# A change to a kernel

A Trainium2 kernel in raw Bass. Each change is traced through the code before it is run; then its result is given, and at the end why.

## The inputs

From the reference program:

~~~python
D_MODEL = 1024
BATCH = 1
SEQ = 512
DEPTH = 2
DEC_BATCH = 8
DEC_SEQ = 8
PAST_LEN = 2048
PAGE_SIZE = 128
HEAD_DIM = 64
N_MIXERS = 4
H_A = D_MODEL // (N_MIXERS * HEAD_DIM)
H_B = D_MODEL // (N_MIXERS * HEAD_DIM)
H_C = D_MODEL // (N_MIXERS * HEAD_DIM)
H_D = D_MODEL // (N_MIXERS * HEAD_DIM)
MIX_WIDTH = (H_A + H_B + H_C + H_D) * HEAD_DIM
DK_B = HEAD_DIM // 2
GLA_RANK = 16
GLA_TAU = 16.0
CHUNK = 64
Q_BLOCK = 128
ROPE_THETA = 500000.0
ROPE_DIMS = HEAD_DIM // 4
DILATIONS = ((128, 1), (512, 4), (2048, 16))
MAX_WINDOW = 2048
SB_BIAS_INIT = -6.0
D_FF = 2 * D_MODEL
EPS = 1e-6
PROJ_SIZES = (
    H_A * HEAD_DIM, H_A * HEAD_DIM, H_A * HEAD_DIM, H_A, H_A, H_A * HEAD_DIM,
    H_B * DK_B, H_B * DK_B, H_B * HEAD_DIM, H_B * HEAD_DIM, GLA_RANK,
    H_C * HEAD_DIM, H_C * HEAD_DIM, H_C * HEAD_DIM,
    H_D * HEAD_DIM, H_D * HEAD_DIM, H_D * HEAD_DIM,
)
N_IN = sum(PROJ_SIZES)
kernel_name = "hybrid_mlstm_gla_dilated_stickbreak_decoder_step"
~~~

The reference program's inputs, by name, type and shape:

~~~text
x_prompt: float32 [1, 512, 1024]
x_sample: float32 [8, 8, 1024]
cache_sb_k: float32 [2, 160, 128, 4, 64]
cache_sb_v: float32 [2, 160, 128, 4, 64]
page_table: int32 [8, 16]
cache_win_k: float32 [2, 8, 2048, 4, 64]
cache_win_v: float32 [2, 8, 2048, 4, 64]
state_mlstm_c: float32 [2, 8, 4, 64, 64]
state_mlstm_n: float32 [2, 8, 4, 64]
state_mlstm_m: float32 [2, 8, 4]
state_gla_s: float32 [2, 8, 4, 32, 64]
g_ffn1_pre: float32 [2, 1024]
w_ffn1_in: float32 [2, 1024, 4096]
w_ffn1_out: float32 [2, 2048, 1024]
g_ffn1_post: float32 [2, 1024]
g_mix_pre: float32 [2, 1024]
w_in: float32 [2, 1024, 3352]
b_ig: float32 [2, 4]
b_fg: float32 [2, 4]
g_head_a: float32 [2, 256]
w_gla_a2: float32 [2, 16, 128]
b_gla_a: float32 [2, 128]
g_head_b: float32 [2, 256]
b_sb: float32 [2, 4]
w_out: float32 [2, 1024, 1024]
g_mix_post: float32 [2, 1024]
g_ffn2_pre: float32 [2, 1024]
w_ffn2_in: float32 [2, 1024, 4096]
w_ffn2_out: float32 [2, 2048, 1024]
g_ffn2_post: float32 [2, 1024]
~~~

## The kernel

This version passes the check below. Parts that the changes do not touch are left out, as marked.

~~~python
from contextlib import ExitStack, contextmanager
import numpy as np
import concourse.bass as bass
from concourse import mybir
ALU = mybir.AluOpType
ACT = mybir.ActivationFunctionType
AX = mybir.AxisListType
F32 = mybir.dt.float32
I32 = mybir.dt.int32
F32R = mybir.dt.float32r
D_MODEL = 1024
SEQ = 512
DEPTH = 2
DEC_BATCH = 8
DEC_SEQ = 8
# ... lines 16 to 21 left out
DK_B = HD // 2
# ... lines 23 to 25 left out
D_FF = 2 * D_MODEL
EPS = 1e-6
ROPE_HALF = HD // 8
THETA = 500000.0
DILATIONS = ((128, 1), (512, 4), (2048, 16))
NEG = -1e30
P = 128
KC = D_MODEL // P
W4 = H * HD
NS = DEC_BATCH * DEC_SEQ
NT = SEQ + NS
PT_TILES = SEQ // P
TILES = PT_TILES + 1
ROWS = [P] * PT_TILES + [NS]
HALF = NT // 2
FF = D_FF // P
# ... lines 42 to 51 left out
def tok(t):
    return slice(t * P, t * P + ROWS[t])
PARTS = ((slice(0, P), slice(0, PT_TILES)), (slice(0, NS), slice(PT_TILES, TILES)))
def constants():
# ... lines 56 to 108 left out
    inv = np.float32(THETA) ** (-np.arange(ROPE_HALF, dtype=f) / np.float32(ROPE_HALF))
    pos = np.concatenate([np.arange(SEQ), PAST_LEN + np.arange(NS) % DEC_SEQ, np.zeros(P - NS)]).astype(f)
    ang = (pos[:, None] * inv[None, :].astype(f)).astype(f)
# ... lines 112 to 114 left out
RESIDENT = ("ident",)
@contextmanager
def stage(nc, name, sems):
    with ExitStack() as st:
        S = dict(**{s: st.enter_context(nc.semaphore(f"{name}_{s}")) for s in sems.split()})
        st2 = ExitStack()
        def sb(n, shape, dt=F32):
            return st.enter_context(nc.sbuf_tensor(f"{name}_{n}", shape, dt))
        with st2:
            block = st2.enter_context(nc.Block())
            yield S, sb, block
        nums = sorted(s.num for s in S.values())
        while nums:
            run = 1
            while run < len(nums) and nums[run] == nums[0] + run:
                run += 1
            nc.all_engine_barrier(sems_to_clear=range(nums[0], nums[0] + run))
            nums = nums[run:]
def stepper(eng, sem):
    n = [0]
    def step(ins):
        n[0] += 1
        ins.then_inc(sem, 1)
# ... lines 138 to 143 left out
SLOT = 2048
def split_products(pe, out, stat_hi, stat_lo, mov_hi, mov_lo, start, stop):
    pe.matmul(out, stat_hi, mov_hi, start=start, stop=False, skip_group_check=True)
    pe.matmul(out, stat_hi, mov_lo, start=False, stop=False, skip_group_check=True)
    return pe.matmul(out, stat_lo, mov_hi, start=False, stop=stop, skip_group_check=True)
WEIGHT_SEMS = "raw_loaded0 raw_loaded1 w_hi w_lo chunk_done "
def weight_buffers(sb, raw=None):
    return dict(raw=raw if raw is not None else sb("w_raw", [P, 2, SLOT]),
                hi=sb("w_hi", [P, 2, SLOT], F32R), lo=sb("w_lo", [P, 2, SLOT], F32R))
# ... lines 153 to 156 left out
def split_scalar(act, S, W, slot, n, turn, reused):
    act.wait_ge(raw_sem(S, slot), 32 * turn + 32)
    if reused:
        act.wait_ge(S["chunk_done"], n - 1)
    act.activation(W["hi"][:, slot], W["raw"][:, slot], ACT.Copy).then_inc(S["w_hi"], 1)
def split_vector(dve, S, W, slot, n):
# ... lines 163 to 192 stand in the diff
    dve.wait_ge(S["pre_gain_loaded"], 16)
# ... lines 194 to 201 stand in the diff
            for half in range(2):
# ... lines 203 to 208 stand in the diff
        for half in range(2):
            if t >= 2:
                pe.wait_ge(S["h_lo"], 2 * (t - 2) + half + 1)
            for c in range(4):
                mm = pe.transpose(E["ps"][:, 2 * (t % 2) + half, c * r:(c + 1) * r],
                                  B["normed"][:r, t % 2, (4 * half + c) * P:(4 * half + c + 1) * P],
# ... lines 215 to 221 stand in the diff
    wv = w[bass.ds(l, 1)].rearrange("o (k p) n -> p (o k) n", p=P)
    for q, (h, k) in enumerate(post_chunks(nk)):
        n = base + q
        if n >= 2:
            weight_room(sp, S, n)
        dst = W["raw"][:, n % 2].rearrange("p (k n) -> p k n", k=4)
        for i in range(0, 4, 2):
            sp.dma_start(dst[:, i:i + 2], wv[:, k + i:k + i + 2, h * 512:(h + 1) * 512]).then_inc(
                raw_sem(S, n % 2), 16)
def post_tensor(pe, E, S, W, a_hi, a_lo, nk, base):
    for q, (h, k) in enumerate(post_chunks(nk)):
# ... lines 233 to 310 stand in the diff
        w_v = w_in[bass.ds(l, 1)].rearrange("o (c p) (b f) -> p b (o c) f", p=P, b=2)
        @block.sync
        def _(sp):
            sp.dma_start(B["gain"][:], layer_row(g_pre, l)).then_inc(S["pre_gain_loaded"], 16)
            def load(slot, n):
                dst = W["raw"][:, slot].rearrange("p (b c f) -> p b c f", b=2, c=KC)
                for b in range(2):
                    sp.dma_start(dst[:, b], w_v[:, b, :, bass.ds(n * P, P)]).then_inc(raw_sem(S, slot), 16)
            load(0, 0)
            load(1, 1)
            with sp.Fori(1, FF // 2) as i:
                for slot in range(2):
                    weight_room(sp, S, 2 * i + slot)
                    load(slot, 2 * i + slot)
            sp.wait_ge(S["normed"], TILES)
            sp.dma_start(B["gain"][:], layer_row(g_post, l)).then_inc(S["post_gain_loaded"], 16)
            post_sync(sp, S, W, w_out, l, FF, FF)
        @block.tensor
        def _(pe):
            pre_tensor(pe, E, S, B)
            def two_chunks(i, first):
                for slot in range(2):
                    n = 2 * i + slot
                    pe.wait_ge(S["w_lo"], n + 1)
                    hi, lo = (W[x][:, slot].rearrange("p (b c f) -> p b c f", b=2, c=KC) for x in ("hi", "lo"))
                    for half in range(2):
# ... lines 337 to 340 left out
                        for b in range(2):
                            for c in range(KC):
                                mm = split_products(pe, E["ps"][:, 2 * k + b, 0:HALF], hi[:, b, c], lo[:, b, c],
                                                    B["hi"][:, c, hs], B["lo"][:, c, hs], c == 0, c == KC - 1)
# ... lines 345 to 348 left out
            with pe.Fori(1, FF // 2) as i:
                two_chunks(i, False)
            pe.wait_ge(S["a_lo"], 2 * FF)
            post_tensor(pe, E, S, W, a_hi, a_lo, FF, FF)
        def a_part(x, i, k):
# ... lines 354 to 362 stand in the diff
                        k = 2 * slot + half
                        if half == 0:
                            act.wait_ge(S["unit_done"], 2 * i + slot + 1)
                        else:
                            act.wait_ge(S["chunk_done"], 2 * i + slot + 1)
                        if not first:
                            act.wait_ge(S["a_lo"], 4 * i + k - 3)
                        act.activation(gate[:, k, :], E["ps"][:, 2 * k, 0:HALF], ACT.Silu).then_inc(S["silu_done"], 1)
                        act.wait_ge(S["a_done"], 4 * i + k + 1)
                        act.activation(a_part(a_hi, i, k), gate[:, k, :], ACT.Copy).then_inc(S["a_hi"], 1)
                    split_scalar(act, S, W, slot, 2 * i + slot + 2, i + 1, True)
# ... lines 374 to 385 stand in the diff
                        k = 2 * slot + half
                        dve.wait_ge(S["silu_done"], 4 * i + k + 1)
                        dve.tensor_tensor(gate[:, k, :], gate[:, k, :], E["ps"][:, 2 * k + 1, 0:HALF],
                                          ALU.mult).then_inc(S["a_done"], 1)
                        dve.wait_ge(S["a_hi"], 4 * i + k + 1)
# ... lines 391 to 397 stand in the diff
    ("turned", ((0, COL["dq"], 2 * W4),)),
    ("rows", ((0, COL["ak"], 2 * W4),)),
    ("rows", ((0, COL["ao"], W4), (W4, COL["cv"], W4))),
    ("rows", ((0, COL["bv"], 2 * W4),)),
# ... lines 402 to 404 left out
AQ, AK, BQ, BK, DQ, DK = 0, 2, 4, 5, 6, 8
GATE_I, GATE_F, LOWRANK = 0, 32, 64
GATE_ROWS = LOWRANK + RANK
QK_SCALE = HD ** -0.5
def project(nc, E, M, l, g_pre, w_in, O):
    sems = PRE_SEMS + WEIGHT_SEMS + "unit_done act_out dve_out ones_set stored"
# ... lines 411 to 417 stand in the diff
        for b, (kind, parts) in enumerate(BLOCKS):
            if kind == "turned":
                width = sum(n for _, _, n in parts)
                units += [(b, kind, m, half) for m in range(width // P) for half in range(2)]
# ... lines 422 to 426 left out
        numbers = [[n for n, u in enumerate(units) if u[0] == b] for b in range(len(BLOCKS))]
        chunks = 2 * len(BLOCKS)
        @block.sync
        def _(sp):
            sp.dma_start(B["gain"][:], layer_row(g_pre, l)).then_inc(S["pre_gain_loaded"], 16)
            for b, (kind, parts) in enumerate(BLOCKS):
                for hc in range(2):
# ... lines 434 to 436 left out
                    dst = W["raw"][:, hc].rearrange("p (c f) -> p c f", c=KH)
# ... lines 438 to 466 left out
        def _(pe):
            pre_tensor(pe, E, S, B)
            for n in range(chunks):
                b, hc = n // 2, n % 2
                pe.wait_ge(S["w_lo"], n + 1)
                hi, lo = (W[x][:, hc].rearrange("p (c f) -> p c f", c=KH) for x in ("hi", "lo"))
                for u in numbers[b]:
# ... lines 474 to 477 left out
                    for c in range(KH):
                        cc = KH * hc + c
                        if kind == "rows":
                            out = E["ps"][:ROWS[m], u % 8, 0:512]
                            ops = (B["hi"][:, cc, tok(m)], B["lo"][:, cc, tok(m)], hi[:, c, :], lo[:, c, :])
                        else:
# ... lines 484 to 487 left out
                            ops = (hi[:, c, cols], lo[:, c, cols], B["hi"][:, cc, hs], B["lo"][:, cc, hs])
                        mm = split_products(pe, out, *ops, cc == 0, cc == KC - 1)
# ... lines 490 to 498 left out
        def copies(n):
# ... lines 500 to 502 left out
            if kind == "turned":
                tile = first_tile[b] + m
                scale = {AK: QK_SCALE, AK + 1: QK_SCALE, BQ: DK_B ** -0.5, DQ: QK_SCALE, DQ + 1: QK_SCALE}.get(tile, 1.0)
                return [(M["TR"][:, tile, hs], bank[:, 0:HALF], scale)]
            if kind == "gates":
                return [(M["gates"][:, hs], bank[:GATE_ROWS, 0:HALF], 1.0)]
            r = ROWS[m]
            lo, hi = bank[:r, 0:W4], bank[:r, W4:512]
            if b == 3:
                return [(M["KA"][:r, m, :], lo, QK_SCALE),
                        (M["VA"][:r, m, :, 0:HD], hi.rearrange("p (h d) -> p h d", h=H), 1.0)]
            if b == 4:
                return [(M["AO"][:r, m, :], lo, 1.0), (M["CV"][:r, m, :], hi, 1.0)]
            whole = {5: M["BVG"], 6: M["CQK"], 7: M["DKV"]}[b]
# ... lines 517 to 526 stand in the diff
                    act.wait_ge(S["chunk_done"], n - 1)
                    act.activation(W["hi"][:, n % 2], W["raw"][:, n % 2], ACT.Copy).then_inc(S["w_hi"], 1)
                if n % 2 == 1:
                    for u in numbers[(n - 2) // 2]:
                        if u % 2 == 0:
                            unit_wait(act, u)
                            for out, src, scale in copies(u):
                                ins = act.activation(out, src, ACT.Copy, scale=scale)
                            ins.then_inc(S["act_out"], 1)
# ... lines 536 to 544 stand in the diff
                if n % 2 == 1:
                    for u in numbers[(n - 2) // 2]:
                        if u % 2 == 1:
                            unit_wait(dve, u)
                            for out, src, scale in copies(u):
                                if scale == 1.0:
                                    ins = dve.tensor_copy(out, src)
                                else:
                                    ins = dve.tensor_scalar(out, src, scale, None, ALU.mult)
                            ins.then_inc(S["dve_out"], 1)
HEAD_SEMS = "squared ssq_done root_done root_inv_done head_scaled head_gated head_turned head_out "
def head_vector(dve, S, B, h, gate):
    n = len(PARTS)
    for rs, ts in PARTS:
        dve.tensor_tensor(B["sq"][rs, ts], h[rs, ts], h[rs, ts], ALU.mult).then_inc(S["squared"], 1)
    dve.wait_ge(S["squared"], n)
    for rs, ts in PARTS:
        dve.tensor_reduce(B["ssq"][rs, ts, :], B["sq"][rs, ts].rearrange("p t (h d) -> p t h d", h=H), AX.X,
                          ALU.add).then_inc(S["ssq_done"], 1)
    dve.wait_ge(S["root_done"], n)
    for rs, ts in PARTS:
        dve.reciprocal(B["ssq"][rs, ts, :], B["ssq"][rs, ts, :]).then_inc(S["root_inv_done"], 1)
    dve.wait_ge(S["root_inv_done"], n)
    for rs, ts in PARTS:
        hv = h[rs, ts].rearrange("p t (h d) -> p t h d", h=H)
        dve.tensor_tensor(hv, hv, B["ssq"][rs, ts, :].unsqueeze(3).to_broadcast(list(hv.shape)),
                          ALU.mult).then_inc(S["head_scaled"], 1)
    dve.wait_ge(S["head_scaled"], n)
    for rs, ts in PARTS:
        dve.tensor_tensor(h[rs, ts], h[rs, ts], gate[rs, ts], ALU.mult).then_inc(S["head_gated"], 1)
def head_scalar_root(act, E, S, B):
    act.wait_ge(S["ssq_done"], len(PARTS))
    for rs, ts in PARTS:
        act.activation(B["ssq"][rs, ts, :], B["ssq"][rs, ts, :], ACT.Sqrt, bias=E["eps"][rs, 0:1],
                       scale=1.0 / HD).then_inc(S["root_done"], 1)
def head_tensor(pe, E, S, h, bank):
    pe.wait_ge(S["head_gated"], len(PARTS))
    for t, r in enumerate(ROWS):
        for pair in range(2):
# ... lines 584 to 586 left out
            pe.transpose(E["ps"][:, bank + n % 2, 0:r], h[:r, t, pair * P:(pair + 1) * P],
                         E["ident"][:r, :r]).then_inc(S["head_turned"], 1)
def head_scalar_out(act, E, M, S, chunk, bank):
    for t, r in enumerate(ROWS):
        for pair in range(2):
            n = 2 * t + pair
            act.wait_ge(S["head_turned"], n + 1)
            act.activation(M["mixT"][:, chunk + pair, tok(t)], E["ps"][:, bank + n % 2, 0:r], ACT.Copy).then_inc(S["head_out"], 1)
def head_buffers(sb):
    return dict(sq=sb("sq", [P, TILES, W4]), ssq=sb("ssq", [P, TILES, H]))
def mlstm(nc, E, M, l, I, O, C):
    sems = HEAD_SEMS + ("consts state bias gains dve_step act_step pe_step dve_to_act act_to_dve dve_to_pe "
# ... lines 599 to 602 left out
    with stage(nc, "ml", sems) as (S, sb, block):
# ... lines 604 to 616 left out
        gain = sb("gain", [P, W4])
# ... lines 618 to 647 left out
        ps = E["ps"]
        first = SEQ
        last = SEQ + DEC_SEQ - 1
# ... lines 651 to 653 left out
        def _(sp):
# ... lines 655 to 658 left out
            sp.dma_start(b_i[:], layer_col(I["b_ig"], l)).then_inc(S["bias"], 16)
            sp.dma_start(b_f[GATE_F:GATE_F + H, :], layer_col(I["b_fg"], l)).then_inc(S["bias"], 16)
            with nc.allow_non_contiguous_dma(reason="32 stabilisers"):
                sp.dma_start(m0[:], I["state_mlstm_m"][bass.ds(l, 1)].rearrange("o r h -> h (o r)")).then_inc(S["bias"], 16)
            sp.dma_start(gain[:], layer_row(I["g_head_a"], l)).then_inc(S["gains"], 16)
# ... lines 664 to 674 left out
            with nc.allow_non_contiguous_dma(reason="the last stabilisers"):
                sp.dma_start(O["p_mlstm_m"][bass.ds(l, 1)].rearrange("o b h -> h (o b)"), m[:, SEQ - 1:SEQ]).then_inc(S["stored"], 16)
                sp.dma_start(O["s_mlstm_m"][bass.ds(l, 1)].rearrange("o r h -> h (o r)"),
                             m[:, last:NT:DEC_SEQ]).then_inc(S["stored"], 16)
# ... lines 679 to 735 left out
                    step(dve.tensor_tensor(qd[j * HD:(j + 1) * HD, h, :], M["TR"][o:o + HD, AQ + h // 2, SEQ:NT],
                                           ps[j * HD:(j + 1) * HD, 6, h * NS:(h + 1) * NS], ALU.mult))
# ... lines 738 to 783 left out
        def _(act):
# ... lines 785 to 795 left out
            for u, (h, c) in enumerate(units):
# ... lines 797 to 800 left out
                act.activation(ex[:r, u % 2, 0:w], ps[:r, u % 2, 0:w], ACT.Exp,
                               bias=cols[:r, 0, c, h:h + 1]).then_inc(S["weights_done"], 1)
# ... lines 803 to 817 left out
        def _(pe):
# ... lines 819 to 833 left out
            def scores(u):
                h, c = units[u]
                r, w, o = ROWS[c], width(c), (h % 2) * HD
                qs = queries(c)
# ... lines 838 to 894 left out
def gla(nc, E, M, l, I, O, C):
# ... lines 896 to 900 left out
    with stage(nc, "gl", sems) as (S, sb, block):
# ... lines 902 to 910 left out
        bias = sb("bias", [P, 1])
        gain = sb("gain", [P, W4])
# ... lines 913 to 925 left out
        kk = sb("kk", [P, NT])
# ... lines 927 to 933 left out
        ps = E["ps"]
# ... lines 935 to 938 left out
        def _(sp):
            for dst, n in ((keep, "keep_b"), (mask, "gla_mask"), (s_mask, "s_gla_mask"), (head, "gla_head"),
                           (head_cols, "gla_cols"), (req_tok, "request_tokens"), (tok_req, "token_request")):
                sp.dma_start(dst[:], C[n]).then_inc(S["consts"], 16)
            sp.dma_start(w2[:], I["w_gla_a2"][bass.ds(l, 1)].rearrange("o r n -> (o r) n")).then_inc(S["params"], 16)
            sp.dma_start(bias[:], layer_col(I["b_gla_a"], l)).then_inc(S["params"], 16)
            sp.dma_start(gain[:], layer_row(I["g_head_b"], l)).then_inc(S["params"], 16)
            sp.wait_ge(S["cleared"], 2)
            for h in range(H):
                sp.dma_start(s_state[h * DK_B:(h + 1) * DK_B, :, h * HD:(h + 1) * HD],
                             I["state_gla_s"][bass.ds(l, 1), :, h].rearrange("o r d e -> d (o r) e")).then_inc(S["states"], 16)
            n = 0
            sp.wait_ge(S["state_new"], NCH)
            for h in range(H):
                sp.dma_start(O["p_gla_s"][bass.ds(l, 1), 0, h].rearrange("o d e -> (o d) e"),
                             state[h * DK_B:(h + 1) * DK_B, NCH, h * HD:(h + 1) * HD]).then_inc(S["stored"], 16)
            sp.wait_ge(S["s_state_new"], DEC_BATCH)
            for h in range(H):
                sp.dma_start(O["s_gla_s"][bass.ds(l, 1), :, h].rearrange("o r d e -> d (o r) e"),
                             s_state[h * DK_B:(h + 1) * DK_B, :, h * HD:(h + 1) * HD]).then_inc(S["stored"], 16)
            sp.wait_ge(S["stored"], 16 * 2 * H)
# ... lines 960 to 985 left out
                dve.tensor_tensor(dst[:], M["TR"][:, x, :], e[:], ALU.mult).then_inc(S["factors_ready"], 1)
# ... lines 987 to 1116 left out
def rotary(nc, E, M, l, O, C):
    with stage(nc, "ro", "consts dve_step turned_q turned_k act_out dve_out stored rotated") as (S, sb, block):
# ... lines 1119 to 1122 left out
        def _(sp):
            sp.dma_start(cos[:], C["cos"]).then_inc(S["consts"], 16)
            sp.dma_start(sin[:], C["sin"]).then_inc(S["consts"], 16)
            sp.wait_ge(S["rotated"], 4)
            sp.dma_start(O["p_win_k"][bass.ds(l, 1)].rearrange("o b (t p) h d -> p (o b t) (h d)", p=P),
                         M["CQK"][:, 0:PT_TILES, W4:]).then_inc(S["stored"], 16)
            sp.dma_start(O["s_win_k"][bass.ds(l, 1)].rearrange("o b t h d -> (o b t) (h d)"),
                         M["CQK"][:NS, PT_TILES, W4:]).then_inc(S["stored"], 16)
            sp.wait_ge(S["stored"], 32)
        @block.vector
        def _(dve):
            step = stepper(dve, S["dve_step"])
            dve.wait_ge(S["consts"], 32)
            for rs, ts in PARTS:
                for t in range(ts.start, ts.stop):
# ... lines 1138 to 1140 left out
                    for k, (x, f) in enumerate(((x1, cos), (x2, sin), (x1, sin), (x2, cos))):
                        ins = dve.tensor_tensor(tmp[rs, k, t], x, f[rs, t, :].unsqueeze(1).to_broadcast(shape), ALU.mult)
# ... lines 1143 to 1156 left out
        def _(act):
            for n in range(2 * TILES):
                t, pair = n // 2, n % 2
                act.wait_ge(S["turned_q"], n + 1)
                act.activation(M["CQT"][:, pair, tok(t)], E["ps"][:, n % 2, 0:ROWS[t]], ACT.Copy,
                               scale=QK_SCALE).then_inc(S["act_out"], 1)
        @block.tensor
        def _(pe):
            pe.wait_ge(S["rotated"], 4)
            for n in range(2 * TILES):
                t, pair = n // 2, n % 2
                r = ROWS[t]
                if n >= 2:
                    pe.wait_ge(S["act_out"], n - 1)
                    pe.wait_ge(S["dve_out"], 3 * TILES + n - 1)
                pe.transpose(E["ps"][:, n % 2, 0:r], M["CQK"][:r, t, pair * P:(pair + 1) * P],
                             E["ident"][:r, :r]).then_inc(S["turned_q"], 1)
                pe.transpose(E["ps"][:, 2 + n % 2, 0:r], M["CQK"][:r, t, W4 + pair * P:W4 + (pair + 1) * P],
                             E["ident"][:r, :r]).then_inc(S["turned_k"], 1)
def prompt_attention(nc, E, M, l, kind, qT, kT, v, chunk, I, C):
# ... lines 1177 to 1179 left out
    with stage(nc, "pw" if window else "pd", sems) as (S, sb, block):
        ps = E["ps"]
# ... lines 1182 to 1186 left out
        total = sb("total", [P, H])
        bias = sb("bias", [P, H])
# ... lines 1189 to 1191 left out
        def _(sp):
            sp.dma_start(mask[:], C["win_mask" if window else "strict_mask"]).then_inc(S["consts"], 16)
            if not window:
                sp.dma_start(bias[:], layer_row(I["b_sb"], l)).then_inc(S["consts"], 16)
# ... lines 1196 to 1267 left out
        def _(act):
            for i in range(PT_TILES):
                w = (i + 1) * P
                if window:
                    act.wait_ge(S["negated"], i + 1)
                    for h in range(H):
                        act.activation(z[:, h, 0:w], z[:, h, 0:w], ACT.Exp, bias=mx[:, h:h + 1],
                                       accum_out=total[:, h:h + 1]).then_inc(S["sums_done"], 1)
# ... lines 1276 to 1295 left out
def sample_attention(nc, E, M, l, I, C):
    ps = E["ps"]
# ... lines 1298 to 1311 left out
    NP_ = len(passes)
# ... lines 1313 to 1328 left out
    with stage(nc, "sa", sems) as (S, sb, block):
# ... lines 1330 to 1347 left out
        total = sb("total", [P, NP_])
# ... lines 1349 to 1388 left out
        def _(sp):
            for dst, src in ((new_mask[:, 0], "s_win_new"), (new_mask[:, 1], "s_sb_new"), (head_cols[:], "head_cols"),
                             (gather[:], "gather_rows"), (pair_head[:], "pair_head"), (bias_rows[:], "bias_rows"),
                             (win_mask[:], "s_win_mask")):
                sp.dma_start(dst, C[src]).then_inc(S["consts"], 16)
            sp.dma_start(b[:], layer_col(I["b_sb"], l)).then_inc(S["bias_loaded"], 16)
            nc.disable_value_cache = True
            for n in range(SLOTS):
                load_unit(sp, False, n)
            for n in range(SLOTS):
                load_unit(sp, True, n)
            for what, p in ORDER:
                if what == "gather":
                    continue
                q = passes[p]
                for n in range(q["unit0"], q["unit0"] + len(q["units"])):
                    if n + SLOTS < len(units):
                        sp.wait_ge(S["turned"] if what == "keys" else S["out_units"], n + 1)
                        load_unit(sp, what == "values", n + SLOTS)
            nc.disable_value_cache = False
        @block.tensor
        def _(pe):
# ... lines 1411 to 1435 left out
            def keys(p):
                q = passes[p]
                first, last = q["unit0"], q["unit0"] + len(q["units"])
# ... lines 1439 to 1506 left out
        def _(act):
# ... lines 1508 to 1513 left out
            def weigh(p):
# ... lines 1515 to 1531 left out
                def last():
# ... lines 1533 to 1535 left out
            def keys(p):
                q = passes[p]
                before = spread_over(weigh(p - 1), len(q["units"]), 1) if p >= 1 else {}
                for x in range(len(q["units"])):
# ... lines 1540 to 1544 left out
                    act.activation(kt[:, n % 2, 0, 0:w], ps[:, 2 * (n % 2), 0:w], ACT.Copy).then_inc(S["kt_act"], 1)
# ... lines 1546 to 1549 left out
            def values(p):
# ... lines 1551 to 1555 left out
                def copy(k):
# ... lines 1557 to 1562 left out
                    act.activation(pT[:r, 0, 0:w], ps[:r, 0, 0:w], ACT.Copy).then_inc(S["pt_act"], 1)
# ... lines 1564 to 1571 left out
            for what, p in ORDER:
# ... lines 1573 to 1576 left out
                else:
# ... lines 1578 to 1580 left out
                    act.activation(M["mixT"][:, chunk:chunk + 2, at:at + SG * DEC_SEQ],
                                   ps[:, 7, 0:64].rearrange("p (k t) -> p k t", k=2), ACT.Copy).then_inc(S["out_copied"], 1)
            nc.disable_value_cache = False
        @block.vector
        def _(dve):
            dve.memset(one[:], 1.0).then_inc(S["ones_ready"], 1)
            dve.wait_ge(S["consts"], 16 * 7)
            for p, q in enumerate(passes):
                qT = M["CQT"] if q["window"] else DQT
                for pair in range(2):
                    qv = qT[:, pair, SEQ + 32 * q["g"]:SEQ + 32 * q["g"] + 32].rearrange("p (s q) -> p s q", q=DEC_SEQ)
                    for h in range(H):
                        ins = dve.tensor_scalar(qb[:, p, pair, :, h, :], qv, pair_head[:, pair, h:h + 1], None, ALU.mult)
                        ins.then_inc(S["q_ready"] if h == H - 1 else S["spread"], 1)
# ... lines 1595 to 1599 left out
            def take(p, k):
# ... lines 1601 to 1612 left out
                if q["window"]:
                    ins = dve.tensor_tensor(dst, src, mk, ALU.add)
                elif k == NC:
                    ins = dve.scalar_tensor_tensor(dst, src, bcol[:, 0:1], mk, ALU.add, ALU.add)
                else:
                    ins = dve.tensor_scalar(dst, src, bcol[:, 0:1], None, ALU.add)
                ins.then_inc(S["z_ready"], 1)
            def weigh(p):
# ... lines 1621 to 1623 left out
                def maximum():
# ... lines 1625 to 1627 left out
                    dve.tensor_scalar(mx[:, p:p + 1], mx[:, p:p + 1], -1.0, None, ALU.mult).then_inc(S["negated"], 1)
                def softplus():
                    dve.wait_ge(S["ln_done"], s)
                    dve.scalar_tensor_tensor(fp, zp, 0.0, fp, ALU.max, ALU.add).then_inc(S["f_done"], 1)
                def sums():
                    dve.wait_ge(S["f_done"], s)
                    dve.tensor_tensor_scan(fp[:, ::-1], one[:, 0:1].to_broadcast([P, q["keys"] + NS]), fp[:, ::-1], 0.0,
                                           ALU.mult, ALU.add).then_inc(S["sum_done"], 1)
# ... lines 1636 to 1638 left out
            def keys(p):
                q = passes[p]
                before = spread_over(weigh(p - 1), len(q["units"]), 0 if passes[p - 1]["window"] else 3) if p >= 1 else {}
                for x, (k, j) in enumerate(q["units"]):
                    n = q["unit0"] + x
                    w = units[n][3] * P
                    dve.wait_ge(S["turned"], n + 1)
# ... lines 1646 to 1654 left out
            def values(p):
# ... lines 1656 to 1671 left out
                if q["window"]:
                    dve.wait_ge(S["a_ready"], p + 1)
                    dve.reciprocal(total[:, p:p + 1], total[:, p:p + 1]).then_inc(S["inv_done"], 1)
                    dve.wait_ge(S["inv_done"], q["g"] + 1)
                    dve.scalar_tensor_tensor(rows[:], ps[:, 6, 0:W4], total[:, p:p + 1], head_cols[:], ALU.mult,
                                             ALU.mult).then_inc(S["rows_ready"], 1)
                else:
                    dve.tensor_tensor(rows[:], ps[:, 6, 0:W4], head_cols[:], ALU.mult).then_inc(S["rows_ready"], 1)
# ... lines 1680 to 1684 left out
            dve.tensor_scalar(E["pages"][:], E["pages"][:], N_POOL, None, ALU.add).then_inc(S["pages_moved"], 1)
            dve.wait_ge(S["pages_moved"], 1)
def output(nc, E, M, l, I):
    with stage(nc, "ou", POST_SEMS + WEIGHT_SEMS + "mix_hi mix_lo") as (S, sb, block):
        W = weight_buffers(sb)
# ... lines 1690 to 1699 stand in the diff
            post_sync(sp, S, W, I["w_out"], l, KC, 0)
        @block.tensor
        def _(pe):
            pe.wait_ge(S["mix_lo"], KC)
            post_tensor(pe, E, S, W, hi, lo, KC, 0)
        @block.scalar
        def _(act):
            split_scalar(act, S, W, 0, 0, 0, False)
# ... lines 1708 to 1714 stand in the diff
            split_vector(dve, S, W, 1, 1)
# ... lines 1716 to 1722 stand in the diff
            return ctx.enter_context(nc.sbuf_tensor(n, shape, dt))
        M = dict(
            TR=sb("TR", [P, 10, NT]), gates=sb("gates", [GATE_ROWS, NT]),
            KA=sb("KA", [P, TILES, W4]), VA=sb("VA", [P, TILES, H, HD + 1]), AO=sb("AO", [P, TILES, W4]),
            CV=sb("CV", [P, TILES, W4]), BVG=sb("BVG", [P, TILES, 2 * W4]), CQK=sb("CQK", [P, TILES, 2 * W4]),
            DKV=sb("DKV", [P, TILES, 2 * W4]))
        M["CQT"], M["CKT"] = M["TR"][:, AQ:AQ + 2, :], M["TR"][:, AK:AK + 2, :]
        project(nc, E, M, l, I["g_mix_pre"], I["w_in"], O)
        M["mixT"] = sb("mixT", [P, KC, NT])
# ... lines 1732 to 1734 left out
        DQT, DKT = M["TR"][:, DQ:DQ + 2, :], M["TR"][:, DK:DK + 2, :]
        prompt_attention(nc, E, M, l, "window", M["CQT"], M["CKT"], M["CV"], 4, I, C)
        prompt_attention(nc, E, M, l, "stick", DQT, DKT, M["DKV"][:, :, W4:], 6, I, C)
        sample_attention(nc, E, M, l, I, C)
        output(nc, E, M, l, I)
def program(nc, I, O, C):
    with ExitStack() as ctx:
        def sb(n, shape, dt=F32):
# ... lines 1743 to 1752 stand in the diff
                sp.dma_start(E["x"][:NS, PT_TILES, :], I["x_sample"].rearrange("b t n -> (b t) n")).then_inc(S["loaded"], 16)
                sp.dma_start(E["ident"][:], C["ident"]).then_inc(S["loaded"], 16)
                sp.dma_start(E["pages"][:], I["page_table"].rearrange("(o b) n -> o (b n)", o=1)).then_inc(S["loaded"], 16)
# ... lines 1756 to 1764 stand in the diff
            ffn(nc, E, l, "f2", I["g_ffn2_pre"], I["w_ffn2_in"], I["w_ffn2_out"], I["g_ffn2_post"])
        with stage(nc, "end", "stored") as (S, _sb, block):
            @block.sync
            def _(sp):
                sp.dma_start(O["y_prompt"].rearrange("b (t p) n -> p (b t) n", p=P), E["x"][:, 0:PT_TILES, :]).then_inc(S["stored"], 16)
                sp.dma_start(O["y_sample"].rearrange("b t n -> (b t) n"), E["x"][:NS, PT_TILES, :]).then_inc(S["stored"], 16)
                sp.wait_ge(S["stored"], 32)
# ... lines 1772 to 1776 left out
OUTPUTS = {
    "y_prompt": (1, SEQ, D_MODEL), "y_sample": (DEC_BATCH, DEC_SEQ, D_MODEL),
# ... lines 1779 to 1791 left out
    arrays, I, O, C = {}, {}, {}, {}
# ... lines 1793 to 1795 left out
        I[name] = nc.dram_tensor(f"in_{name}", a.shape, mybir.dt.from_np(a.dtype), kind="ExternalInput").ap()
# ... lines 1797 to 1804 left out
~~~

## The check

Each version is built for the chip and then run in the instruction-level simulator with its race detector on. The run must end, and the outputs must be finite and agree with the reference within bounds. A version can fail by a data race, a semaphore race, a deadlock, NaN or inf, wrong values, a read of memory that it has not written, or a refusal by the build. The simulator fills memory that was never written with NaN and refuses most reads of bytes that still belong to an earlier tile.

## Change 1, to the kernel above

~~~diff
--- before.py
+++ after.py
@@ -163,30 +163,26 @@
     dve.wait_ge(S["w_hi"], n + 1)
     dve.tensor_tensor(W["lo"][:, slot], W["raw"][:, slot], W["hi"][:, slot].bitcast(F32),
                       ALU.subtract).then_inc(S["w_lo"], 1)
-PRE_SEMS = "pre_gain_loaded squares_done rms_done inv_done normed turned h_hi h_lo "
+PRE_SEMS = "pre_gain_loaded rms_done inv_done normed turned h_hi h_lo "
 def pre_buffers(sb, work):
-    return dict(scratch=work[:, 2 * D_MODEL:3 * D_MODEL], gain=sb("gain", [P, D_MODEL]),
-                rms=sb("pre_rms", [P, TILES]), inv=sb("pre_inv", [P, TILES]),
-                normed=work[:, 0:2 * D_MODEL].rearrange("p (s n) -> p s n", s=2),
+    return dict(gain=sb("gain", [P, D_MODEL]), rms=sb("pre_rms", [P, TILES]), inv=sb("pre_inv", [P, TILES]),
+                normed=work.rearrange("p (s n) -> p s n", s=2),
                 hi=sb("h_hi", [P, KC, NT], F32R), lo=sb("h_lo", [P, KC, NT], F32R))
 def pre_view(x, t, half):
     return x[:, 4 * half:4 * half + 4, tok(t)]
 def pre_bank(E, t, half):
     return E["ps"][:, 2 * (t % 2) + half, 0:4 * ROWS[t]].rearrange("p (c r) -> p c r", c=4)
-def pre_scalar(act, E, S, B):
-    for t, r in enumerate(ROWS):
-        if t > 0:
-            act.wait_ge(S["squares_done"], t)
-        act.activation(B["scratch"][:r, :], E["x"][:r, t, :], ACT.Square,
-                       accum_out=E["sumsq"][:r, t:t + 1]).then_inc(S["squares_done"], 1)
-    act.wait_ge(S["squares_done"], TILES)
+WEIGHTS_AFTER = {1: 0, 3: 1}
+def pre_scalar(act, E, S, B, split):
     act.activation(B["rms"][:, :], E["sumsq"][:, :], ACT.Sqrt, bias=E["eps"][:, 0:1],
                    scale=1.0 / D_MODEL).then_inc(S["rms_done"], 1)
     for t in range(TILES):
         for half in range(2):
             act.wait_ge(S["turned"], 2 * t + half + 1)
             act.activation(pre_view(B["hi"], t, half), pre_bank(E, t, half), ACT.Copy).then_inc(S["h_hi"], 1)
-def pre_vector(dve, E, S, B):
+        if t in WEIGHTS_AFTER:
+            split(WEIGHTS_AFTER[t])
+def pre_vector(dve, E, S, W, B):
     dve.wait_ge(S["rms_done"], 1)
     dve.reciprocal(B["inv"][:, :], B["rms"][:, :]).then_inc(S["inv_done"], 1)
     dve.wait_ge(S["inv_done"], 1)
@@ -194,8 +190,8 @@
     for t in range(TILES + 1):
         if t < TILES:
             r = ROWS[t]
-            if t == TILES - 1:
-                dve.wait_ge(S["squares_done"], TILES)
+            if t >= 2:
+                dve.wait_ge(S["turned"], 2 * t - 2)
             dve.scalar_tensor_tensor(B["normed"][:r, t % 2, :], E["x"][:r, t, :], B["inv"][:r, t:t + 1],
                                      B["gain"][:r, :], ALU.mult, ALU.mult).then_inc(S["normed"], 1)
         if t > 0:
@@ -203,6 +199,9 @@
                 dve.wait_ge(S["h_hi"], 2 * (t - 1) + half + 1)
                 dve.tensor_tensor(pre_view(B["lo"], t - 1, half), pre_bank(E, t - 1, half),
                                   pre_view(B["hi"], t - 1, half).bitcast(F32), ALU.subtract).then_inc(S["h_lo"], 1)
+            if t - 1 in WEIGHTS_AFTER:
+                n = WEIGHTS_AFTER[t - 1]
+                split_vector(dve, S, W, n, n)
 def pre_tensor(pe, E, S, B):
     for t, r in enumerate(ROWS):
         pe.wait_ge(S["normed"], t + 1)
@@ -215,7 +214,7 @@
                                   E["ident"][:r, :r])
             mm.then_inc(S["turned"], 1)
     pe.wait_ge(S["h_lo"], 2 * TILES)
-POST_SEMS = "post_gain_loaded half_done y_act y_dve y_squares y_rms y_inv scaled added "
+POST_SEMS = "post_gain_loaded half_done y_squares y_gained y_base y_rms y_inv added x_squares "
 def post_chunks(nk):
     return [(h, k) for h in range(2) for k in range(0, nk, 4)]
 def post_sync(sp, S, W, w, l, nk, base):
@@ -233,78 +232,96 @@
         n = base + q
         pe.wait_ge(S["w_lo"], n + 1)
         hi, lo = (W[x][:, n % 2].rearrange("p (k n) -> p k n", k=4) for x in ("hi", "lo"))
-        for kk in range(4):
-            for t, r in enumerate(ROWS):
-                if h == 1 and k + kk == 0:
-                    pe.wait_ge(S["y_act"] if t % 2 == 0 else S["y_dve"], t // 2 + 1)
-                mm = split_products(pe, E["ps"][:r, t, 0:512], a_hi[:, k + kk, tok(t)], a_lo[:, k + kk, tok(t)],
-                                    hi[:, kk], lo[:, kk], k + kk == 0, k + kk == nk - 1)
-                if k + kk == nk - 1 and t < TILES - 1:
-                    mm.then_inc(S["half_done"], 1)
+        last = k + 4 == nk
+        order = [(kk, t) for t in range(TILES) for kk in range(4)] if last else [
+            (kk, t) for kk in range(4) for t in range(TILES)]
+        for kk, t in order:
+            r = ROWS[t]
+            if h == 1 and k + kk == 0:
+                pe.wait_ge(S["y_squares"], t + 1)
+                pe.wait_ge(S["y_gained"], t + 1)
+            mm = split_products(pe, E["ps"][:r, t, 0:512], a_hi[:, k + kk, tok(t)], a_lo[:, k + kk, tok(t)],
+                                hi[:, kk], lo[:, kk], k + kk == 0, k + kk == nk - 1)
+            if k + kk == nk - 1 and t < TILES - 1:
+                mm.then_inc(S["half_done"], 1)
         mm.then_inc(S["chunk_done"], 1)
-def post_split_scalar(act, S, W, nk, base, h):
-    total = base + len(post_chunks(nk))
+def post_splits(nk, base, h, late):
     per = nk // 4
-    for q in range(h * per, (h + 1) * per):
-        n = base + q + 2
-        if n < total:
-            split_scalar(act, S, W, n % 2, n, n // 2, True)
-def post_split_vector(dve, S, W, nk, base, h):
-    total = base + len(post_chunks(nk))
-    per = nk // 4
-    for q in range(h * per, (h + 1) * per):
-        n = base + q + 2
-        if n < total:
-            split_vector(dve, S, W, n % 2, n)
+    qs = range((h + 1) * per - 1, (h + 1) * per) if late else range(h * per, (h + 1) * per - 1)
+    return [base + q + 2 for q in qs if q + 2 < len(post_chunks(nk))]
 def post_wait(eng, S, h, t, nk, base):
     if t < TILES - 1:
         eng.wait_ge(S["half_done"], (TILES - 1) * h + t + 1)
     else:
         eng.wait_ge(S["chunk_done"], base + (h + 1) * nk // 4)
-def post_scalar(act, E, S, W, y, scratch, rms, nk, base, weight):
+def post_buffers(sb):
+    return dict(squares=sb("y_squares", [P, 2, TILES]), base=sb("y_base", [P, TILES]), rms=sb("y_rms", [P, TILES]),
+                inv=sb("y_inv", [P, TILES]))
+def post_scalar(act, E, S, W, Y, scratch, x_scratch, nk, base):
+    def x_squares(t):
+        r = ROWS[t]
+        act.wait_ge(S["added"], t + 1)
+        if t > 0:
+            act.wait_ge(S["x_squares"], t)
+        act.activation(x_scratch[:r], E["x"][:r, t, :], ACT.Square,
+                       accum_out=E["sumsq"][:r, t:t + 1]).then_inc(S["x_squares"], 1)
     for h in range(2):
-        post_split_scalar(act, S, W, nk, base, h)
-        for t in range(0, TILES, 2):
+        for n in post_splits(nk, base, h, False):
+            split_scalar(act, S, W, n % 2, n, n // 2, True)
+        for t, r in enumerate(ROWS):
             post_wait(act, S, h, t, nk, base)
-            act.activation(y[:ROWS[t], h, t * 512:(t + 1) * 512], E["ps"][:ROWS[t], t, 0:512],
-                           ACT.Copy).then_inc(S["y_act"], 1)
-    act.wait_ge(S["y_act"], 2 * 3)
-    act.wait_ge(S["y_dve"], 2 * 2)
-    for t, r in enumerate(ROWS):
-        if t > 0:
-            act.wait_ge(S["y_squares"], t)
-        act.activation(scratch[:r].rearrange("p (h n) -> p h n", h=2), y[:r, :, t * 512:(t + 1) * 512], ACT.Square,
-                       accum_out=E["sumsq"][:r, t:t + 1]).then_inc(S["y_squares"], 1)
-    act.wait_ge(S["y_squares"], TILES)
-    act.activation(rms[:, :], E["sumsq"][:, :], ACT.Sqrt, bias=E["eps"][:, 1:2] if weight == 0.5 else E["eps"][:, 0:1],
-                   scale=1.0 / D_MODEL / weight ** 2).then_inc(S["y_rms"], 1)
-def post_vector(dve, E, S, W, y, gain, rms, inv, nk, base):
+            if h + t > 0:
+                act.wait_ge(S["y_squares"], TILES * h + t)
+            act.activation(scratch[:r], E["ps"][:r, t, 0:512], ACT.Square,
+                           accum_out=Y["squares"][:r, h, t:t + 1]).then_inc(S["y_squares"], 1)
+            if h == 1:
+                act.wait_ge(S["y_squares"], TILES + t + 1)
+                act.wait_ge(S["y_base"], 1)
+                act.activation(Y["rms"][:r, t:t + 1], Y["squares"][:r, 1, t:t + 1], ACT.Sqrt, bias=Y["base"][:r, t:t + 1],
+                               scale=Y["scale"]).then_inc(S["y_rms"], 1)
+                if t > 0:
+                    x_squares(t - 1)
+        for n in post_splits(nk, base, h, True):
+            split_scalar(act, S, W, n % 2, n, n // 2, True)
+    x_squares(TILES - 1)
+def post_vector(dve, E, S, W, Y, y, gain, nk, base):
     for h in range(2):
-        post_split_vector(dve, S, W, nk, base, h)
-        for t in range(1, TILES, 2):
+        for n in post_splits(nk, base, h, False):
+            split_vector(dve, S, W, n % 2, n)
+        if h == 0:
+            dve.wait_ge(S["post_gain_loaded"], 16)
+        for t, r in enumerate(ROWS):
             post_wait(dve, S, h, t, nk, base)
-            dve.tensor_copy(y[:ROWS[t], h, t * 512:(t + 1) * 512], E["ps"][:ROWS[t], t, 0:512]).then_inc(S["y_dve"], 1)
-    dve.wait_ge(S["y_rms"], 1)
-    dve.reciprocal(inv[:, :], rms[:, :]).then_inc(S["y_inv"], 1)
-    dve.wait_ge(S["y_inv"], 1)
-    dve.wait_ge(S["post_gain_loaded"], 16)
-    for t, r in enumerate(ROWS):
-        yt = y[:r, :, t * 512:(t + 1) * 512]
-        dve.scalar_tensor_tensor(yt, yt, inv[:r, t:t + 1], gain[:r, :].rearrange("p (h n) -> p h n", h=2),
-                                 ALU.mult, ALU.mult).then_inc(S["scaled"], 1)
-    for t, r in enumerate(ROWS):
-        dve.wait_ge(S["scaled"], t + 1)
-        xt = E["x"][:r, t, :].rearrange("p (h n) -> p h n", h=2)
-        dve.tensor_tensor(xt, xt, y[:r, :, t * 512:(t + 1) * 512], ALU.add).then_inc(S["added"], 1)
+            dve.tensor_tensor(y[:r, h, t * 512:(t + 1) * 512], E["ps"][:r, t, 0:512], gain[:r, h * 512:(h + 1) * 512],
+                              ALU.mult).then_inc(S["y_gained"], 1)
+            if h == 1:
+                dve.wait_ge(S["y_rms"], t + 1)
+                dve.reciprocal(Y["inv"][:r, t:t + 1], Y["rms"][:r, t:t + 1]).then_inc(S["y_inv"], 1)
+                dve.wait_ge(S["y_inv"], t + 1)
+                dve.wait_ge(S["y_gained"], TILES + t + 1)
+                xt = E["x"][:r, t, :].rearrange("p (h n) -> p h n", h=2)
+                dve.scalar_tensor_tensor(xt, y[:r, :, t * 512:(t + 1) * 512], Y["inv"][:r, t:t + 1], xt,
+                                         ALU.mult, ALU.add).then_inc(S["added"], 1)
+        if h == 0:
+            dve.wait_ge(S["y_squares"], TILES)
+            for t, r in enumerate(ROWS):
+                ins = dve.tensor_scalar(Y["base"][:r, t:t + 1], Y["squares"][:r, 0, t:t + 1], Y["scale"], Y["eps"],
+                                        ALU.mult, ALU.add)
+            ins.then_inc(S["y_base"], 1)
+        for n in post_splits(nk, base, h, True):
+            split_vector(dve, S, W, n % 2, n)
 def ffn(nc, E, l, name, g_pre, w_in, w_out, g_post):
     sems = PRE_SEMS + POST_SEMS + WEIGHT_SEMS + "unit_done silu_done a_done a_hi a_lo"
     WORK = 3 * D_MODEL
     with stage(nc, name, sems) as (S, sb, block):
         room = sb("room", [P, WORK + 2 * SLOT])
-        B = pre_buffers(sb, room[:, 0:WORK])
+        B = pre_buffers(sb, room[:, 0:2 * D_MODEL])
+        Y = post_buffers(sb)
+        Y["scale"], Y["eps"] = 4.0 / D_MODEL, 4.0 * EPS
         W = weight_buffers(sb, room[:, WORK:].rearrange("p (s n) -> p s n", s=2))
         y = room[:, 0:2 * WORK].rearrange("p (h n) -> p h n", h=2)
-        y_scratch = room[:, WORK + TILES * 512:WORK + TILES * 512 + D_MODEL]
+        y_scratch = room[:, TILES * 512:WORK]
+        x_scratch = room[:, WORK + TILES * 512:WORK + TILES * 512 + D_MODEL]
         a_hi = sb("a_hi", [P, FF, NT], F32R)
         a_lo = sb("a_lo", [P, FF, NT], F32R)
         gate = sb("gate", [P, 4, HALF])
@@ -354,9 +371,7 @@
             return x[:, bass.ds(2 * i + k // 2, 1), (k % 2) * HALF:(k % 2 + 1) * HALF].rearrange("p o n -> p (o n)")
         @block.scalar
         def _(act):
-            split_scalar(act, S, W, 0, 0, 0, False)
-            split_scalar(act, S, W, 1, 1, 0, False)
-            pre_scalar(act, E, S, B)
+            pre_scalar(act, E, S, B, lambda n: split_scalar(act, S, W, n, n, 0, False))
             def two_chunks(i, first):
                 for slot in range(2):
                     for half in range(2):
@@ -374,12 +389,10 @@
             two_chunks(0, True)
             with act.Fori(1, FF // 2) as i:
                 two_chunks(i, False)
-            post_scalar(act, E, S, W, y, y_scratch, B["rms"], FF, FF, 0.5)
+            post_scalar(act, E, S, W, Y, y_scratch, x_scratch, FF, FF)
         @block.vector
         def _(dve):
-            split_vector(dve, S, W, 0, 0)
-            split_vector(dve, S, W, 1, 1)
-            pre_vector(dve, E, S, B)
+            pre_vector(dve, E, S, W, B)
             with dve.Fori(0, FF // 2) as i:
                 for slot in range(2):
                     for half in range(2):
@@ -391,7 +404,7 @@
                         dve.tensor_tensor(a_part(a_lo, i, k), gate[:, k, :], a_part(a_hi, i, k).bitcast(F32),
                                           ALU.subtract).then_inc(S["a_lo"], 1)
                     split_vector(dve, S, W, slot, 2 * i + slot + 2)
-            post_vector(dve, E, S, W, y, B["gain"], B["rms"], B["inv"], FF, FF)
+            post_vector(dve, E, S, W, Y, y, B["gain"], FF, FF)
 BLOCKS = (
     ("turned", ((0, COL["aq"], 2 * W4),)),
     ("turned", ((0, COL["bq"], W4),)),
@@ -411,7 +424,7 @@
     KH = KC // 2
     GATE_COL = W4
     with stage(nc, "pr", sems) as (S, sb, block):
-        B = pre_buffers(sb, sb("work", [P, 3 * D_MODEL]))
+        B = pre_buffers(sb, sb("work", [P, 2 * D_MODEL])[:])
         W = weight_buffers(sb)
         w_v = w_in[bass.ds(l, 1)].rearrange("o (c p) f -> p (o c) f", p=P)
         units = []
@@ -517,10 +530,10 @@
             return [(whole[:r, m, :], bank[:r, :], 1.0)]
         @block.scalar
         def _(act):
-            for n in range(2):
+            def split(n):
                 act.wait_ge(raw_sem(S, n), raw_count(n))
                 act.activation(W["hi"][:, n], W["raw"][:, n], ACT.Copy).then_inc(S["w_hi"], 1)
-            pre_scalar(act, E, S, B)
+            pre_scalar(act, E, S, B, split)
             for n in range(2, chunks + 2):
                 if n < chunks:
                     act.wait_ge(raw_sem(S, n % 2), raw_count(n))
@@ -536,9 +549,7 @@
         @block.vector
         def _(dve):
             dve.memset(M["VA"][:, :, :, HD:HD + 1], 1.0).then_inc(S["ones_set"], 1)
-            split_vector(dve, S, W, 0, 0)
-            split_vector(dve, S, W, 1, 1)
-            pre_vector(dve, E, S, B)
+            pre_vector(dve, E, S, W, B)
             for n in range(2, chunks + 2):
                 if n < chunks:
                     split_vector(dve, S, W, n % 2, n)
@@ -1690,10 +1701,12 @@
         hi = sb("mix_hi", [P, KC, NT], F32R)
         lo = sb("mix_lo", [P, KC, NT], F32R)
         gain = sb("gain", [P, D_MODEL])
-        rms = sb("rms", [P, TILES])
-        inv = sb("inv", [P, TILES])
-        y = M["TR"][:].rearrange("p m n -> p (m n)")[:, 0:2 * TILES * 512].rearrange("p (h n) -> p h n", h=2)
-        y_scratch = W["raw"][:, 0, 0:D_MODEL]
+        Y = post_buffers(sb)
+        Y["scale"], Y["eps"] = 1.0 / D_MODEL, EPS
+        turned = M["TR"][:].rearrange("p m n -> p (m n)")
+        y = turned[:, 0:2 * TILES * 512].rearrange("p (h n) -> p h n", h=2)
+        y_scratch = turned[:, 2 * TILES * 512:2 * TILES * 512 + 512]
+        x_scratch = W["raw"][:, 0, 0:D_MODEL]
         @block.sync
         def _(sp):
             sp.dma_start(gain[:], layer_row(I["g_mix_post"], l)).then_inc(S["post_gain_loaded"], 16)
@@ -1708,7 +1721,7 @@
             split_scalar(act, S, W, 1, 1, 0, False)
             for c in range(KC):
                 act.activation(hi[:, c], M["mixT"][:, c], ACT.Copy).then_inc(S["mix_hi"], 1)
-            post_scalar(act, E, S, W, y, y_scratch, rms, KC, 0, 1.0)
+            post_scalar(act, E, S, W, Y, y_scratch, x_scratch, KC, 0)
         @block.vector
         def _(dve):
             split_vector(dve, S, W, 0, 0)
@@ -1716,7 +1729,7 @@
             for c in range(KC):
                 dve.wait_ge(S["mix_hi"], c + 1)
                 dve.tensor_tensor(lo[:, c], M["mixT"][:, c], hi[:, c].bitcast(F32), ALU.subtract).then_inc(S["mix_lo"], 1)
-            post_vector(dve, E, S, W, y, gain, rms, inv, KC, 0)
+            post_vector(dve, E, S, W, Y, y, gain, KC, 0)
 def mixing(nc, E, l, I, O, C):
     with ExitStack() as ctx:
         def sb(n, shape, dt=F32):
@@ -1743,10 +1756,11 @@
             return ctx.enter_context(nc.sbuf_tensor(n, shape, dt))
         E = dict(
             x=sb("x", [P, TILES, D_MODEL]),
-            ident=sb("ident", [P, P]), sumsq=sb("sumsq", [P, TILES]), eps=sb("eps", [P, 2]),
+            ident=sb("ident", [P, P]), sumsq=sb("sumsq", [P, TILES]), eps=sb("eps", [P, 1]),
             pages=sb("pages", [1, DEC_BATCH * N_PAGES], I32),
             ps=ctx.enter_context(nc.psum_tensor("ps", [P, 8, 512], F32)))
-        with stage(nc, "start", "loaded") as (S, _sb, block):
+        with stage(nc, "start", "loaded cleared squares_done") as (S, stage_sb, block):
+            scratch = stage_sb("scratch", [P, D_MODEL])
             @block.sync
             def _(sp):
                 sp.dma_start(E["x"][:, 0:PT_TILES, :], I["x_prompt"].rearrange("b (t p) n -> p (b t) n", p=P)).then_inc(S["loaded"], 16)
@@ -1756,9 +1770,17 @@
                 sp.wait_ge(S["loaded"], 64)
             @block.vector
             def _(dve):
-                dve.memset(E["sumsq"][:], 0.0)
-                dve.memset(E["eps"][:, 0:1], EPS)
-                dve.memset(E["eps"][:, 1:2], 4 * EPS)
+                dve.memset(E["sumsq"][:], 0.0).then_inc(S["cleared"], 1)
+                dve.memset(E["eps"][:], EPS)
+            @block.scalar
+            def _(act):
+                act.wait_ge(S["loaded"], 64)
+                act.wait_ge(S["cleared"], 1)
+                for t, r in enumerate(ROWS):
+                    if t > 0:
+                        act.wait_ge(S["squares_done"], t)
+                    act.activation(scratch[:r], E["x"][:r, t, :], ACT.Square,
+                                   accum_out=E["sumsq"][:r, t:t + 1]).then_inc(S["squares_done"], 1)
         with nc.Fori(0, DEPTH) as l:
             ffn(nc, E, l, "f1", I["g_ffn1_pre"], I["w_ffn1_in"], I["w_ffn1_out"], I["g_ffn1_post"])
             mixing(nc, E, l, I, O, C)
~~~

### Trace

1. The hunks, in order.
 - Pre phase: `squares_done` is dropped and `normed` takes all of a 2·1024-float work area. `pre_scalar` starts at Sqrt on `E["sumsq"]`. The first two weight splits move behind tiles 1 and 3, and `normed` gains a `turned` wait.
 - Post tensor: the last chunk of each half runs tile by tile, and PE waits on `y_squares` and `y_gained`.
 - Post scalar and vector: rewritten. ACT squares PSUM bank t, DVE multiplies bank t by gain, the root is per tile, x is updated per tile, and ACT fills `E["sumsq"]` for the next stage.
 - `ffn`, `project`, `output`: new buffers, scratch slices and calls.
 - `program`: `eps` becomes [P,1], and the start stage gains a scalar block and `scratch`.

2. Who writes `E["sumsq"]` before the first Sqrt? The start stage does: DVE memsets it and increments `cleared`, and ACT waits `loaded` 64 (four DMAs of 16) and `cleared` 1, then squares tiles 0..4 with `accum_out`. Rows 64..127 of column 4 keep 0. Later, f1's post phase feeds `project`, `output` feeds f2, and f2 feeds the next layer's f1. Each hand-over crosses the `all_engine_barrier` that ends a stage. The accumulators are reused on one column twice per layer in the old code too, so a fresh value per instruction is what its passing result required. The `eps` memset has no increment, but its first reader is in the next stage.

3. Does `normed` get overwritten too early? At t=2 DVE waits `turned` 2, which is tile 0's two halves; at t=4 it waits 6, which is tile 2. Two increments per tile match `2 * t - 2`. PE's transpose of tile 2 waits `h_lo` 1 and 2, issued by DVE at its t=1 trip.

4. Can the moved splits block? ACT: hi for tiles 0 and 1, split 0, tiles 2 and 3, split 1, tile 4. DVE at t=2: normed(2), lo(1), then split 0 waiting `w_hi` 1. ACT's split 0 needs only the raw load, issued by SP without any wait on DVE. At t=4 normed(4) precedes lo(3) and split 1. Counts `w_hi` and `w_lo` still run 1, 2. No cycle.

5. `post_splits` with nk=16, base=16: h=0 early gives q=0..2, so n=18, 19, 20; late gives 21. h=1 early gives 22, 23 (q=6 fails `q + 2 < 8`); late gives none. With nk=8, base=0: h=0 gives 2, then late 3; h=1 gives none. Every chunk is split once and in order.

6. Is the late split a deadlock? Split 21 waits `chunk_done` 20, which is chunk 19, the end of half 0. Chunk 19 needs `w_lo` 20, and splits 18..20 precede the tile loop. Split 20 waits 19, which is chunk 18. PE's chunk 20 waits `y_squares` and `y_gained` t+1, both from the h=0 loops, which depend only on half 0. Chunk 21 then needs `w_lo` 22, given after those loops. For `output`, split 3 waits `chunk_done` 2, also the end of half 0. It closes.

7. `half_done` counts: the last chunk orders t outer, kk inner, and each t<4 increments once at its final k. Half 0 reaches 4 and half 1 reaches 8; `post_wait` asks 4h+t+1, and tile 4 asks `chunk_done` 20 or 24. Since the Trainium skill states that matmuls complete in program order, the count names the right tile.

8. ACT's half 1, by hand: square(0), wait `y_squares` 6, wait `y_base` 1, root(0) gives `y_rms` 1. At t=1, square and root, then x_squares(0) waits `added` 1. DVE at t=0: `y_gained` 6, wait `y_rms` 1, reciprocal, wait, update, `added` 1. DVE at t=1 needs `y_rms` 2, which ACT issues before x_squares(0). At the end x_squares(4) waits `added` 5. There is no cycle. `y_base` rises on the last of five tensor_scalars; the VectorE queue is strict FIFO, and the same marking of the last of several copies appears in `project`.

9. Overlaps in `room` (7168 floats). Raw is 3072..7167; y half 0 is 0..2559, `y_scratch` 2560..3071, y half 1 3072..5631, `x_scratch` 5632..6655. Does y half 1 overwrite raw still being read? Its first write follows `half_done` 5, which PE signals after `w_lo` 24, hence after both splits' reads and all loads. `x_scratch` follows `added`, later still. Half 0 overwrites `normed` only after PE consumed it. In `output`, TR has 5760 floats: y takes 5120, `y_scratch` ends at 5632. `x_scratch` is raw slot 0, last loaded for n=2, consumed before half 1 ends.

10. Values: base = scale·sq0+eps and root = sqrt(scale·sq1+base). With 4/1024 and 4·EPS, the inverse is half of 1/sqrt(mean+EPS), as the old weight 0.5 gave; `output` uses 1. The gain product is taken before the inverse, which commutes. `scalar_tensor_tensor` computes y·inv+x. Shapes [r,2,512] agree, and gain is waited for at 16 before its first read; `ffn` reloads it only after `normed` 5.

11. Do ACT and DVE touch one PSUM bank together? `act.activation(scratch[:r], E["ps"][:r, t, 0:512], ACT.Square` and `dve.tensor_tensor(... E["ps"][:r, t, 0:512]` both start from the same `post_wait`, and nothing orders them. The old code gave even tiles to ACT and odd to DVE. The Trainium skill states that on silicon two engines reading one bank and quadrant at once raise `PSUM_COLLISION`, reads against reads included. Both accesses here are reads, so memory contents cannot depend on their order, and in a simulator of instructions the values stay right. PE overwrites the bank only after both counts. Whether the detector reports unordered reads is not settled by any printed line; this stays a real hazard.

12. Space in `output`: M is 95,056 bytes, the stage's weights, hi/lo and gain 90,112, E about 21,600, together near 206,800 of about 212,800; new columns add about 60 bytes. `ffn` is near 202,300. The start stage's 4 KiB scratch is alone with E.

13. Weighing: counts, lifetimes and arithmetic close. The riskiest access is the unordered pair of reads of bank t; PE's waits on `y_squares` and `y_gained` order them against any write. If a failure comes, a reported bank conflict (B) is the likeliest. The forecast is a pass.

Verdict before the run: it passes the check (chance of passing: 66 in 100).

### Result

The version failed with a data race.

~~~text
PsumBankConflict: PSUM bank conflict (core 0): Activation READ(ps) and the earlier DVE READ(ps) both use PSUM bank 0, partitions 0-31, and nothing orders them: the earlier instruction is DVE instruction #104 and engine Activation is only synchronized with DVE instructions through #102.
Prior Instruction I-1573 : DVE TensorTensor wait:S[f1_half_done]>=1 out=[dt.float32@f1_room_set:[[7168, 128], [1, 512]]] in=[dt.float32@ps_set:[[4096, 128], [1, 512]], dt.float32@f1_gain_set:[[1024, 128], [1, 512]]] op=AluOpType.mult  update:S[f1_y_gained]++1
Current Instruction I-1384 : ACT Activation wait:S[f1_half_done]>=1 out=[dt.float32@f1_room_set+2560:[[7168, 128], [1, 512]], dt.float32@f1_y_squares_set:[[10, 128], [1, 1]]] in=[dt.float32@ps_set:[[4096, 128], [1, 512]], 0, 1, 0] func=ActivationFunctionType.Square  update:S[f1_y_squares]++1
~~~

## Trying a fix

Step 11 found it. The message's DVE TensorTensor (I-1573, #104) and Activation Square (I-1384) both wait only `half_done` 1, read bank 0, and ACT is synchronized with DVE only through #102. DVE must wait for tile t's `y_squares`, which half 1's root needs anyway.

~~~diff
--- before.py
+++ after.py
@@ -293,4 +293,5 @@
         for t, r in enumerate(ROWS):
             post_wait(dve, S, h, t, nk, base)
+            dve.wait_ge(S["y_squares"], TILES * h + t + 1)
             dve.tensor_tensor(y[:r, h, t * 512:(t + 1) * 512], E["ps"][:r, t, 0:512], gain[:r, h * 512:(h + 1) * 512],
                               ALU.mult).then_inc(S["y_gained"], 1)
~~~

Each gain product now follows ACT's square of the same bank: counts 1 to 5, then 6 to 10. PE's existing waits order the next half's overwrite. ACT's square of tile t waits for no update later than tile t-2, so no cycle forms. No buffer is added. The remaining risk is a second fault hidden by this early stop, such as a left-out wait around the reused `room` or `TR` space; the printed orderings make a pass likely. Chance of passing: 86 in 100.

The patched version passed the check.

The run confirms that the new DVE wait orders both reads of bank t and that no second fault stops the check; it was not run on a chip. The patch cures the fault and gives up the overlap of the two reads. It makes PE's `y_squares` wait redundant.

## Why change 1 failed

Two engines' accesses to one PSUM bank and quadrant need an order even when both are reads; the PSUM page of the Trainium skill and the check's `PsumBankConflict` both say so. The previous version kept its post-phase PSUM reads in different banks: ACT took `range(0, TILES, 2)` and DVE `range(1, TILES, 2)`.

On a chip the fault is real too if the reads overlap (not run): by that page, colliding readers mostly get wrong data.

The trace in hindsight. The forecast was wrong. Step 11 found the exact pair and the missing order, then set them aside: "Both accesses here are reads, so memory contents cannot depend on their order". On a chip that inference is false, since colliding reads can return wrong data, which then goes into `y` and the sums of squares. The step leaned on the values staying right in the simulator and left the detector's treatment of reads open. Yet the check fails a version by a data race, and the page that step 11 cited includes reads against reads. Both were in view, so step 13 should have forecast a failure instead of a pass.

Step 2 rests partly on the passing code's behaviour for `accum_out`. Its "twice per layer" is a miscount: in the old code `pre_scalar` and `post_scalar` each filled `E["sumsq"]` three times per layer, six in all, which does not weaken its argument. The counts of steps 5, 6 and 7 hold on a recount. Step 13's statement that PE's waits order the reads against writes is true, but those waits do not order the reads against each other. Step 8's finding of no cycle still holds with the added wait, as the run of the patched version bears out.

To carry over. When a change makes ScalarE and VectorE both read one PSUM bank after the same matmul wait, look for a semaphore between the two reads. Reads by two different engines in one bank and quadrant count as a conflict when nothing orders them.
